# A change to a kernel

A Trainium2 kernel in Tile. Each change is traced through the code before it is run; then its result is given, and at the end why.

## The inputs

From the reference program:

~~~python
D_MODEL = 1024
BATCH = 1
SEQ = 512
DEPTH = 2
N_GROUPS = 4
GROUP_HEADS = 4
GROUP_WIDTH = D_MODEL // N_GROUPS
HEAD_DIM = GROUP_WIDTH // GROUP_HEADS
MIX_WIDTH = N_GROUPS * GROUP_WIDTH
CONV_WIDTH = 3
RWKV_DECAY_RANK = 64
RWKV_ICLR_RANK = 64
RWKV_GATE_RANK = 128
RWKV_GN_EPS = 64e-5
RET_CHUNK = 128
MLA_Q_RANK = 384
MLA_KV_RANK = 128
MLA_NOPE = 64
MLA_ROPE = 32
MLA_V = 64
ATTN_BLOCK = 128
D_FF = 2816
ROPE_BASE = 10000.0
NORM_EPS = 1e-6
MAX_POS_OFFSET = 4096
IN_SPLITS = (
    GROUP_WIDTH, GROUP_WIDTH, GROUP_WIDTH,
    GROUP_WIDTH, GROUP_WIDTH, GROUP_WIDTH,
    RWKV_DECAY_RANK, RWKV_DECAY_RANK,
    RWKV_ICLR_RANK, RWKV_ICLR_RANK,
    RWKV_GATE_RANK,
    GROUP_WIDTH, GROUP_WIDTH, GROUP_WIDTH, GROUP_WIDTH,
    MLA_Q_RANK, MLA_KV_RANK + MLA_ROPE,
)
IN_WIDTH = sum(IN_SPLITS)
kernel_name = 'hybrid_parallel_mixer_encoder'
~~~

The reference program's inputs, by name, type and shape:

~~~text
x: float32 [1, 512, 1024]
positions: int32 [1, 512]
ffn1_norm: float32 [2, 1024]
ffn1_w_gate: float32 [2, 1024, 2816]
ffn1_w_up: float32 [2, 1024, 2816]
ffn1_w_down: float32 [2, 2816, 1024]
mix_norm: float32 [2, 1024]
w_in: float32 [2, 1024, 3488]
w_out: float32 [2, 1024, 1024]
conv_w: float32 [2, 3, 256]
rwkv_w0_f: float32 [2, 256]
rwkv_w0_b: float32 [2, 256]
rwkv_w2_f: float32 [2, 64, 256]
rwkv_w2_b: float32 [2, 64, 256]
rwkv_a0_f: float32 [2, 256]
rwkv_a0_b: float32 [2, 256]
rwkv_a2_f: float32 [2, 64, 256]
rwkv_a2_b: float32 [2, 64, 256]
rwkv_g2: float32 [2, 128, 256]
rwkv_k_k: float32 [2, 256]
rwkv_k_a: float32 [2, 256]
rwkv_r_k: float32 [2, 4, 64]
rwkv_lnx_g: float32 [2, 256]
rwkv_lnx_b: float32 [2, 256]
ret_gn_g: float32 [2, 256]
mla_q_a_norm: float32 [2, 384]
mla_q_b: float32 [2, 384, 384]
mla_kv_a_norm: float32 [2, 128]
mla_kv_b: float32 [2, 128, 512]
ffn2_norm: float32 [2, 1024]
ffn2_w_gate: float32 [2, 1024, 2816]
ffn2_w_up: float32 [2, 1024, 2816]
ffn2_w_down: float32 [2, 2816, 1024]
final_norm: float32 [1024]
~~~

## The kernel

This version passes the check below. Parts that the changes do not touch are left out, as marked.

~~~python
import math
from contextlib import ExitStack
import numpy as np
import concourse.bass as bass
import concourse.tile as tile
from concourse import mybir
F32 = mybir.dt.float32
F32R = mybir.dt.float32r
I32 = mybir.dt.int32
AF = mybir.ActivationFunctionType
ALU = mybir.AluOpType
AX = mybir.AxisListType
P = 128
D = 1024
KD = D // P
T = 512
NT = T // P
L = 2
FF = 2816
NF = FF // P
HALF = NF // 2
W = 256
AHEAD = 4000
PIECE = 512
MLA_TAGS = (("mm", "mm", "mm"), ("mm", "mm", "mm"), ("b", "a", "mm"), ("b", "a", "mm"))
H = 4
N = 64
C = 64
NC = T // C
QR = 384
EPS = 1e-6
GN_EPS = 64e-5
C0 = math.exp(-0.5)
CX, CB, CC = 0, 256, 512
RR, RK, RV = 768, 1024, 1280
WD, AD, GD = 1536, 1664, 1792
TQ, TK, TV, TG = 1920, 2176, 2432, 2688
QA, CKV, KR = 2944, 3328, 3456
WOUT = [0, 1, 4, 5, 2, 3, 6, 7]
VEC = {}
# ... lines 41 to 54 left out
CON = {}
def _consts():
    p = np.arange(P)
    parts = []
    def add(name, a):
        a = np.asarray(a, np.float32).reshape(P, -1)
        CON[name] = (sum(x.shape[1] for x in parts), a.shape[1])
        parts.append(a)
    add("ident", np.eye(P))
    add("hm2", np.stack([p < 64, p >= 64], 1))
    add("ones", np.ones((P, 1)))
    s = np.zeros((P, P))
    for r in range(64):
        s[r, (r % 32)::32] = 1.0
    add("krsum", s)
    i64 = np.arange(64)
    row = (p % 64)[:, None]
    for par in range(2):
        f = [row <= i64, row < i64]
        b = [row >= i64, row > i64]
        add(f"gm{par}", np.concatenate((f + b[::-1]) if par == 0 else (f[::-1] + b), 1))
    add("nm", np.concatenate([row < i64, row > i64], 1))
    t = np.arange(T)
    add("sm", np.broadcast_to((t % C != 0), (P, T)))
    inv_r = (10000.0 ** (-np.arange(32) / 32)).astype(np.float32)
    inv_m = (10000.0 ** (-np.arange(16) / 16)).astype(np.float32)
    ir = inv_r[p % 32]
    im = inv_m[p % 16]
    one, zero = np.ones(P), np.zeros(P)
    sg_r = np.where(p % 64 < 32, -1.0, 1.0)
    add("rc", np.stack([ir, 0.25 * one, math.pi / 2 * one, one], 1))
    add("rs", np.stack([ir, zero, zero, sg_r], 1))
    is_cos = (p % 64) < 32
    sg_m = np.where(p % 32 < 16, -1.0, 1.0)
    add("mt", np.stack([im, np.where(is_cos, 0.25, 0.0), np.where(is_cos, math.pi / 2, 0.0),
                        np.where(is_cos, 1.0, sg_m)], 1))
    lg = np.log(1.0 - 2.0 ** (-5.0 - np.arange(H, dtype=np.float64)))
    kd = np.zeros((P, NT, H))
    for tt in range(NT):
        j = (tt % 2) * P + p
        e = (256 - j) if tt < 2 else j
        kd[:, tt, :] = np.exp(e[:, None] * lg[None])
    add("kd", kd)
    c = np.concatenate(parts, 1)
    big = []
    u = np.arange(384)
    for h in range(H):
        big.append(np.exp(lg[h] * np.abs(u[None] - 128 - p[:, None])))
    qd = np.zeros((P, 2, T))
    for j in range(2):
        for e in range(2):
            ex = np.where(t < 256, 256 - t, t - 256)
            qd[64 * e:64 * e + 64, j] = np.exp(ex * lg[2 * j + e])[None]
    big.append(qd.reshape(P, -1))
    return c.astype(np.float32), np.concatenate(big, 1).astype(np.float32)
_consts()
class K:
    NV, NFS = 19, 24
    def __init__(self, ctx, tc, I, out, dbg=None):
        self.ctx, self.tc, self.nc, self.I, self.out = ctx, tc, tc.nc, I, out
        self.dbg = dbg or {}
    def dump(self, name, ap):
        if name in self.dbg:
            self.nc.sync.dma_start(self.dbg[name], ap)
    def setup(self):
        tc, nc, I = self.tc, self.nc, self.I
        e = self.ctx.enter_context
        self.per = e(tc.tile_pool(name="per", bufs=1))
        self.ring = e(tc.tile_pool(name="ring", bufs=2))
        self.tmp = e(tc.tile_pool(name="tmp", bufs=2))
        self.psp = e(tc.tile_pool(name="ps", bufs=2, space=bass.MemoryType.PSUM))
        self.dr = e(tc.tile_pool(name="dr", bufs=2, space=bass.MemoryType.DRAM))
        per = self.per
        self.vec = per.tile([P, _vec_layout()], F32, name="vec")
        nc.sync.dma_start(self.vec, I["vec"])
        warm = self.tmp.tile([P, 1], F32, name="warm", bufs=1)
        nc.vector.memset(warm, 0.0)
        nc.scalar.activation(warm, warm, AF.Copy, scale=1.0)
        self.x = [self.ft(f"x{d}") for d in range(KD)]
        first = self.ring.tile([P, 2048], F32, name="w_raw", tag="w_raw", bufs=2)
        self.first = first
        for d in range(KD):
            nc.sync.dma_start(self.x[d], I["xT"][:, d, :])
            if d in (0, 3):
                q = 512 * (d // 3)
                nc.sync.dma_start(first[:, q:q + 512], I["gu1"][0, 0][:, q:q + 512])
        nc.sync.dma_start(first[:, 1024:2048], I["gu1"][0, 0][:, 1024:2048])
        self.con_t = per.tile([P, I["con"].shape[1]], F32, name="con_t")
        nc.sync.dma_start(self.con_t, I["con"])
        self.rc = per.tile([P, T], F32, name="rc")
        self.rs = per.tile([P, T], F32, name="rs")
        self.mt = per.tile([P, T], F32, name="mt")
    def vt(self, name, shape=(P, 2, T), dt=F32):
        return self.per.tile(list(shape), dt, name=name, tag="v", bufs=self.NV)
    def ft(self, name, shape=(P, T), dt=F32):
        return self.per.tile(list(shape), dt, name=name, tag="f", bufs=self.NFS)
    def ht(self, name, shape=(P, 2, T), dt=F32):
        return self.per.tile(list(shape), dt, name=name, tag="h", bufs=KD)
    def ps(self, name, tag, shape=(P, T)):
        return self.psp.tile(list(shape), F32, name=name, tag=tag, bufs={"mm": 3, "a": 2, "b": 3}[tag])
    def con(self, name):
        a, n = CON[name]
        return self.con_t[:, a:a + n]
    def v(self, name, l, j=0):
        c = VEC[(name, l)] + j
        return self.vec[:, c:c + 1]
    def rope_tables(self):
        nc, V, A = self.nc, self.nc.vector, self.nc.scalar
        M = 1.5 * 2.0 ** 23
# ... lines 164 to 170 left out
        for key, dst in (("rc", self.rc), ("rs", self.rs), ("mt", self.mt)):
# ... lines 172 to 181 left out
            V.tensor_scalar(ang, ang, -lim, None, ALU.max)
            A.activation(dst, ang, AF.Sin, scale=col(3))
    def rsqrt(self, out, ss, n, scale, eps, who="r", op=ALU.add):
        V = self.nc.vector
        v = self.tmp.tile([P, 16], F32, name="rq_v", tag="rq_v" + who)[:, :n]
        t = self.tmp.tile([P, 16], F32, name="rq_t", tag="rq_t" + who)[:, :n]
        r = self.tmp.tile([P, 16], F32, name="rq_r", tag="rq_r" + who)[:, :n]
        V.tensor_scalar(v, ss, scale, eps, ALU.mult, op)
        V.tensor_scalar(r.bitcast(I32), v.bitcast(I32), 1, None, ALU.logical_shift_right)
        V.tensor_scalar(r.bitcast(I32), r.bitcast(I32), -1.0, float(0x5f3759df), ALU.mult, ALU.add)
        for i in range(3):
            V.tensor_tensor(t, r, r, ALU.mult)
            V.scalar_tensor_tensor(t, t, -0.5, v, ALU.mult, ALU.mult)
            V.scalar_tensor_tensor(out if i == 2 else r, t, 1.5, r, ALU.add, ALU.mult)
    def bcast(self, ps, nat):
        for tt in range(NT):
            m = self.nc.tensor.matmul(ps[:, P * tt:P * tt + P], nat[:, tt:tt + 1].to_broadcast([P, P]),
                                      self.con("ident"), start=True, stop=True)
        return m
    def bcast2(self, ps, src, t):
        nc = self.nc
        nc.vector.tensor_copy(t.rearrange("p (t h n) -> p t h n", t=NT, h=2),
                              src.unsqueeze(3).to_broadcast([P, NT, 2, N]))
        for tt in range(NT):
            nc.tensor.transpose(ps[:, P * tt:P * tt + P], t[:, P * tt:P * tt + P], self.con("ident"))
    def norm_part(self, d, gain, l, square=True):
        nc, V, A = self.nc, self.nc.vector, self.nc.scalar
        x = self.x[d]
# ... lines 210 to 212 left out
        if gain == "final_norm":
            self.norm_square(d, True)
            o = self.ft("o")
            A.activation(o, x, AF.Copy, scale=self.v(gain, 0, d))
            self.xo.append(o)
            return
        hl = self.ht(f"xg{d}", dt=F32R)
        g = self.v(gain, l, d)
        A.activation(hl[:, 0], x, AF.Copy, scale=g)
        V.scalar_tensor_tensor(hl[:, 1], x, g, hl[:, 0].bitcast(F32), ALU.mult, ALU.subtract)
        self.xh.append(hl[:, 0])
        self.xl.append(hl[:, 1])
        if square:
            self.norm_square(d)
    def norm_square(self, d, last=False):
        nc, A, x = self.nc, self.nc.scalar, self.x[d]
        if d == 0:
            A.activation(self.acc, x, AF.Square)
        else:
            self.sq = self.ft("sq")
            A.activation(self.sq, x, AF.Square)
            if d < KD - 1 or not last:
                nc.gpsimd.tensor_tensor(self.acc, self.acc, self.sq, ALU.add)
    def norm_sum(self, last=False):
# ... lines 237 to 239 left out
        for i, a in enumerate((acc, self.sq)[:1 + last]):
            for tt in range(NT):
                c = NT * i + tt
                m = nc.tensor.matmul(ps[:, c:c + 1], a[:, P * tt:P * tt + P], self.con("ones"), start=True, stop=True)
        rn = self.tmp.tile([P, NT], F32, name="rn", tag="rn")
        ss = ps[:, 0:NT]
        if last:
            ss = self.tmp.tile([P, NT], F32, name="ss", tag="m_s2", bufs=1)
# ... lines 248 to 252 left out
    def norm_spread(self, last=False):
        nc, V = self.nc, self.nc.vector
        pb = self.ps("pb", "a")
        m = self.bcast(pb, self.rn)
        rb = self.tmp.tile([P, T], F32, name="rb", tag="rb", bufs=1)
        (nc.scalar.copy if last else V.tensor_copy)(rb, pb)
        self.rb, self.pb = rb, pb
        return m
    def split(self, raw, n, piece=1024):
        hi = self.ring.tile([P, 1152], F32R, name="w_hi", tag="w_hi", bufs=2)[:, :n]
        lo = self.ring.tile([P, 1152], F32R, name="w_lo", tag="w_lo", bufs=2)[:, :n]
        with self.tc.high_priority(offset=AHEAD):
            for a in range(0, n, piece):
                s = slice(a, min(a + piece, n))
                self.split_hi = self.nc.scalar.copy(hi[:, s], raw[:, s])
                self.nc.vector.tensor_tensor(lo[:, s], raw[:, s], hi[:, s].bitcast(F32), ALU.subtract)
        return hi, lo
    def load(self, src, n):
        raw = self.ring.tile([P, 2048], F32, name="w_raw", tag="w_raw", bufs=2)[:, :n]
        self.nc.sync.dma_start(raw, src)
        return raw
    def mm3(self, ps, hi, lo, xh, xl, start, stop):
        T_ = self.nc.tensor
        T_.matmul(ps, hi, xh, start=start, stop=False)
        T_.matmul(ps, hi, xl, start=False, stop=False)
        T_.matmul(ps, lo, xh, start=False, stop=stop)
    def ffn(self, l, which, then, between=None):
        nc, V, A = self.nc, self.nc.vector, self.nc.scalar
        wgu, wdn = self.I[f"gu{which}"], self.I[f"dn{which}"]
        for half in range(2):
            gh, gl = [], []
            for f in range(HALF):
# ... lines 285 to 290 left out
                for o, ps in ((0, pg), (1, pu)):
                    hi, lo = self.split(raw[:, 1024 * o:1024 * o + 1024], 1024, 512 if begin else 1024)
                    if begin and o == 1:
                        with self.tc.issue_after(self.split_hi.ins):
# ... lines 295 to 307 left out
                V.tensor_tensor(g, pu, s, ALU.mult)
                hl = self.vt(f"g{f}", dt=F32R)
                A.copy(hl[:, 0], g)
                V.tensor_tensor(hl[:, 1], g, hl[:, 0].bitcast(F32), ALU.subtract)
# ... lines 312 to 329 left out
WIN = {}
WIN_COLS = []
def _win_layout():
    for name, start, n in (("wd", WD, 1), ("ad", AD, 1), ("k", RK, 2), ("r", RR, 2), ("gd", GD, 1),
                           ("ckv", CKV, 1), ("qa", QA, 3), ("cc", CC, 2), ("cx", CX, 2), ("cb", CB, 2),
                           ("tq", TQ, 2), ("tk", TK, 2), ("tg", TG, 2)):
        WIN[name] = (len(WIN_COLS), n)
        for i in range(n):
            WIN_COLS.append(np.arange(start + P * i, start + P * i + P))
_win_layout()
class Mixers:
    def __init__(self, k, l):
        self.k, self.l = k, l
        self.nc, self.tc = k.nc, k.tc
    def run(self):
        k, l, nc = self.k, self.l, self.nc
        self.xs = xs = k.dr.tile([P, KD, T], F32, name="xs")
# ... lines 347 to 359 left out
        for j in range(2):
            self.y_split(j, self.yc[j], k.vt(f"ys{j}", dt=F32R))
        self.retention()
        self.rwkv_norm()
# ... lines 364 to 369 left out
    def x_back(self):
        k = self.k
        for d in range(0, KD, 2):
            t = k.vt("x2")
            for i in range(2):
                k.x[d + i] = t[:, i]
                self.nc.sync.dma_start(k.x[d + i], self.xs[:, d + i])
# ... lines 377 to 393 left out
    def proj_nat(self, src, n, dst):
        k, l = self.k, self.l
        pieces = []
        for o in range(2):
            if n == W and o == 1:
                raw = raw_[:, 4 * n:]
            else:
                raw_ = k.load(src[:, 4 * n * o:(4 * n * o + 4 * n) if n > W else 8 * n], 4 * n if n > W else 8 * n)
                raw = raw_[:, :4 * n]
            pieces.append(k.split(raw, 4 * n, 2 * n))
        mm = self.nc.tensor.matmul
        for tt in range(NT):
            ps = k.ps("pn", "mm")[:, 0:n]
            sl = slice(P * tt, P * tt + P)
            for d in range(KD):
                hi, lo = pieces[d // 4]
                q = slice(n * (d % 4), n * (d % 4) + n)
                mm(ps, k.xh[d][:, sl], hi[:, q], start=d == 0, stop=False)
                mm(ps, k.xh[d][:, sl], lo[:, q], start=False, stop=False)
                mm(ps, k.xl[d][:, sl], hi[:, q], start=False, stop=d == KD - 1)
            a = 0
            for o, w in dst(tt):
                self.nc.vector.tensor_scalar(o, ps[:, a:a + w], self.rn[:, tt:tt + 1], None, ALU.mult)
                a += w
    def y_split(self, i, y, hl):
        self.nc.scalar.copy(hl[:, 0], y)
        self.nc.vector.tensor_tensor(hl[:, 1], y, hl[:, 0].bitcast(F32), ALU.subtract)
        self.y[i] = hl
    def w_out(self, span, then=None):
        k, l, nc = self.k, self.l, self.nc
        for d in range(KD):
            a, b = span(d)
            raw = k.load(k.I["wo"][l, d][:, P * a:P * b], P * (b - a))
            hi, lo = k.split(raw, P * (b - a))
            ps = k.ps("po", "b" if then is None else "mm")
            for n in range(b - a):
                y = self.y[WOUT[a + n]]
# ... lines 431 to 434 left out
    def conv(self):
        k, l, nc, V = self.k, self.l, self.nc, self.nc.vector
        G = nc.gpsimd
# ... lines 438 to 459 left out
    def retention_in(self):
        k, l, nc, V, A, G = self.k, self.l, self.nc, self.nc.vector, self.nc.scalar, self.nc.gpsimd
        def roped(name, j, scale):
            ps = self.proj(name, j)
            t = k.ft("ro_t")
# ... lines 465 to 487 left out
        self.krn = krn = k.tmp.tile([P, NT, 64], F32, name="krn", bufs=1)
# ... lines 489 to 491 left out
    def retention(self):
        k, l, nc, V, A, G = self.k, self.l, self.nc, self.nc.vector, self.nc.scalar, self.nc.gpsimd
        mm = nc.tensor.matmul
# ... lines 495 to 497 left out
        for j in range(2):
            big = k.ring.tile([P, 2048], F32, name="ret_big", tag="w_raw", bufs=2)
# ... lines 500 to 522 left out
            for e in range(2):
                h = 2 * j + e
                r = slice(64 * e, 64 * e + 64)
                for c in range(2):
                    i = slice(256 * c, 256 * c + 256)
                    ms = k.ft("ret_ms")
                    ps = k.ps("ret_ps", "mm")
                    for s in range(2):
                        jt = 2 * c + s
                        mm(ps[:, 256 * s:256 * s + 256], kk[j][r, P * jt:P * jt + P], q[j][r, i], start=True, stop=True)
                    for s in range(2):
                        V.tensor_tensor(ms[:, 256 * s:256 * s + 256], ps[:, 256 * s:256 * s + 256],
                                        toe[e][:, 128 - 128 * s:384 - 128 * s], ALU.mult)
                    mm(po[r, i], st[r, N * (1 - c):N * (1 - c) + N], qd[r, i], start=True, stop=False)
                    for s in range(2):
                        jt = 2 * c + s
                        mm(po[r, i], vv(jt)[:, N * h:N * h + N], ms[:, 256 * s:256 * s + 256],
                           start=False, stop=s == 1)
            o, sq = k.ft("ret_o"), k.ft("ret_sq")
            V.tensor_tensor(o, po, self.rg[j], ALU.mult)
# ... lines 543 to 545 left out
    def retention_end(self):
        k, l, nc, V, A, G = self.k, self.l, self.nc, self.nc.vector, self.nc.scalar, self.nc.gpsimd
        mm = nc.tensor.matmul
        outs = self.ret
        sp = k.ps("ret_ss", "mm")
        for j, (_, sq) in enumerate(outs):
            for tt in range(NT):
                c = 8 * j + 2 * tt
                mm(sp[:, c:c + 2], sq[:, P * tt:P * tt + P], k.con("hm2"), start=True, stop=True)
        r = k.tmp.tile([P, 16], F32, name="r8", tag="r8", bufs=1)
        k.rsqrt(r, sp[:, 0:16], 16, 1.0 / N, EPS, "f")
        for j, (o, sq) in enumerate(outs):
# ... lines 558 to 560 left out
            k.dump(f"yret{j}_{l}", o)
            self.y_split(4 + j, o, k.vt(f"ys{4 + j}", dt=F32R))
    def latents(self):
        k, l, nc, V, A, G = self.k, self.l, self.nc, self.nc.vector, self.nc.scalar, self.nc.gpsimd
        mm = nc.tensor.matmul
        def latent(name, n):
            ts, acc = [], None
            for i in range(n):
                ps = self.proj(name, i)
                t = k.ft("m_lat")
                V.tensor_scalar(t, ps, k.v("qa_norm" if name == "qa" else "kv_norm", l, i), None, ALU.mult)
                sq = k.ft("m_sq")
                A.activation(sq, ps, AF.Square)
# ... lines 574 to 579 left out
    def latents_end(self):
        k, l, nc, V, A, G = self.k, self.l, self.nc, self.nc.vector, self.nc.scalar, self.nc.gpsimd
        mm = nc.tensor.matmul
        def latent(name, n):
            ts, acc = self.lat[name]
            sp = k.ps("m_ss", "mm")
            for tt in range(NT):
                mm(sp[:, tt:tt + 1], acc[:, P * tt:P * tt + P], k.con("ones"), start=True, stop=True)
            ss = k.tmp.tile([P, NT], F32, name="m_s2", tag="m_s2", bufs=1)
            V.tensor_tensor(ss, sp[:, 0:NT], self.rn, ALU.mult)
            V.tensor_tensor(ss, ss, self.rn, ALU.mult)
            f = k.tmp.tile([P, NT], F32, name=f"m_f{name}", bufs=1)
            k.rsqrt(f, ss, NT, 1.0 / (P * n), EPS, "f")
            V.tensor_tensor(f, f, self.rn, ALU.mult)
            return ts, f
        pk = k.ps("m_pkr", "mm")
        for tt in range(NT):
            nc.tensor.transpose(pk[0:64, P * tt:P * tt + P], self.krn[:, tt], k.con("ident"))
        kr = k.ft("m_kr")
        V.tensor_tensor(kr[0:64], pk[0:64], k.mt[0:64], ALU.mult)
# ... lines 600 to 603 left out
        pk = k.ps("m_pk", "mm")
        mm(pk, k.con("krsum")[0:64], kr[0:64], start=True, stop=True)
        self.krr = k.ft("m_krr")
        A.copy(self.krr, pk)
        self.qa, self.fq = latent("qa", 3)
        V.tensor_scalar(self.fq, self.fq, (64 + 32) ** -0.5, None, ALU.mult)
    def mla_in(self):
        k, l, nc, V, A = self.k, self.l, self.nc, self.nc.vector, self.nc.scalar
        mm = nc.tensor.matmul
# ... lines 613 to 615 left out
        for i in range(3):
            nc.sync.dma_start(wq[i], k.I["qb"][l, i])
        self.mv = v = k.ht("m_v", shape=(P, NT, W))
        for t in range(2):
            pv = k.ps("m_pv", "mm")
            for s in range(2):
                tt = 2 * t + s
                mm(pv[:, W * s:W * s + W], ckv[:, P * tt:P * tt + P], wkv[:, 256:512], start=True, stop=True)
            A.copy(v[:, 2 * t:2 * t + 2].rearrange("p a b -> p (a b)"), pv)
        self.kT, self.qT = [], []
        for j in range(2):
            kT = k.ht("m_kT")
            pk = k.ps("m_pkn", "mm")
            mm(pk, wkv[:, P * j:P * j + P], ckv, start=True, stop=True)
            for e in range(2):
                r, o = slice(64 * e, 64 * e + 64), slice(64 - 64 * e, 128 - 64 * e)
                A.copy(kT[r, e], pk[r])
                V.tensor_copy(kT[o, e], self.krr[o])
            self.kT.append(kT)
        for h in range(H):
# ... lines 636 to 639 left out
            if e == 0:
                qT = k.ht("m_qT")
            r, o = slice(64 * e, 64 * e + 64), slice(64 - 64 * e, 128 - 64 * e)
            V.tensor_tensor(qT[o, e], pq[o], k.mt[o], ALU.mult)
            A.copy(qT[r, e], pq[r])
            self.qT.append(qT[:, e])
    def mla(self, j):
        k, l, nc, V, A = self.k, self.l, self.nc, self.nc.vector, self.nc.scalar
        mm = nc.tensor.matmul
        ident = k.con("ident")
        fq, v = self.fq, self.mv
        for h in (2 * j, 2 * j + 1):
# ... lines 652 to 657 left out
            for qt in range(NT):
                sl = slice(P * qt, P * qt + P)
                sc = k.ps("m_sc", tag[0])
                mm(sc, qT[:, sl], kT, start=True, stop=True)
                sm = k.tmp.tile([P, 4], F32, name="sm", tag="sm", bufs=3)
                V.tensor_reduce(sm[:, 0:1], sc, AX.X, ALU.max)
                V.tensor_scalar(sm[:, 1:2], sm[:, 0:1], fq[:, qt:qt + 1], -1.0, ALU.mult, ALU.mult)
                p = pp[qt // 2][:, qt % 2]
                A.activation(p, sc, AF.Exp, bias=sm[:, 1:2], scale=fq[:, qt:qt + 1], accum_out=sm[:, 2:3])
                V.reciprocal(sm[:, 3:4], sm[:, 2:3])
                V.tensor_scalar(p, p, sm[:, 3:4], None, ALU.mult)
            pT = [k.ft("m_pT") for _ in range(NT)]
            for kt in range(NT):
                pt = k.ps("m_ptp", tag[1])
                for qt in range(NT):
                    nc.tensor.transpose(pt[:, P * qt:P * qt + P], pp[qt // 2][:, qt % 2, P * kt:P * kt + P], ident)
                (A.copy if kt % 2 else V.tensor_copy)(pT[kt], pt)
            po = k.ps("m_po", tag[2])
            r = slice(64 * e, 64 * e + 64)
            for kt in range(NT):
                mm(po[r], v[:, kt, N * h:N * h + N], pT[kt], start=kt == 0, stop=kt == NT - 1)
            (A.copy if e else V.tensor_copy)(y[r], po[r])
            if e:
                k.dump(f"ymla{j}_{l}", y)
                self.y_split(6 + j, y, k.vt(f"ys{6 + j}", dt=F32R))
    def rwkv_in(self):
        k, l, nc, V, A, G = self.k, self.l, self.nc, self.nc.vector, self.nc.scalar, self.nc.gpsimd
        mm = nc.tensor.matmul
        c4 = lambda ap: ap.rearrange("p (a b t) -> p a b t", b=2, t=C)
        KQ = self.KQ = {(d, j): k.vt(f"KQ{d}{j}", shape=(P, 4, 4, C)) for d in range(2) for j in range(2)}
        KB = self.KB = {(d, j): k.vt(f"KB{d}{j}", shape=(P, 4, 4, C)) for d in range(2) for j in range(2)}
        own = lambda t: t[:, :, 0::3, :]
        oth = lambda t: t[:, :, 1:3, :]
        Pd = self.Pd = k.tmp.tile([P, 2, 2, NC], F32, name="Pd", bufs=1)
        lr = k.vt("wd_ad")
        wd, ad = lr[:, 0], lr[:, 1]
        pw = self.proj("wd", 0)
        pa = self.proj("ad", 0, k.norm_sum, 0)
        kt, rt = k.vt("rk_k"), k.vt("rk_r")
        pk = self.proj("k", 0, k.norm_spread, 2)
        self.rn, self.rb = k.rn, k.rb
# ... lines 699 to 701 left out
        for name, t in (("k", kt), ("r", rt)):
            for j in range(2):
                ps = self.proj(name, j) if pk is None else pk
                pk = None
                V.tensor_tensor(t[:, j], ps, self.rb, ALU.mult)
        w2 = k.ft("w2")
        nc.sync.dma_start(w2, k.I["w2a2"][l])
        ka1 = k.tmp.tile([P, 2], F32, name="ka1", tag="ka1", bufs=1)
# ... lines 710 to 712 left out
        for d in range(2):
            fb = "fb"[d]
            row = slice(64 * d, 64 * d + 64)
            sg, a = k.vt("sg"), k.vt("a")
            for j in range(2):
                ps = k.ps("ps_w", "b")
                mm(ps, w2[row, P * j:P * j + P], wd[row], start=True, stop=True)
                A.activation(sg[:, j], ps, AF.Sigmoid, bias=k.v("w0_" + fb, l, j))
                ps = k.ps("ps_a", "a")
                mm(ps, w2[row, W + P * j:W + P * j + P], ad[row], start=True, stop=True)
                A.activation(a[:, j], ps, AF.Sigmoid, bias=k.v("a0_" + fb, l, j))
            sig.append((sg, a))
        sp = k.ps("kk_ss", "a")
        sq = k.vt("kk_sq")
        for j in range(2):
            A.activation(sq[:, j], kt[:, j], AF.Square, scale=k.v("k_k", l, j))
            for tt in range(NT):
                o = 4 * tt + 2 * j
                mm(sp[:, o:o + 2], sq[:, j, P * tt:P * tt + P], k.con("hm2"), start=True, stop=True)
        r = k.tmp.tile([P, 16], F32, name="kk_r", tag="kk_r", bufs=1)
        k.rsqrt(r, sp[:, 0:16], 16, 1.0, 1e-24, op=ALU.max)
        kkn = k.vt("kkn")
        for j in range(2):
            pb = k.ps("kk_pb", "ba"[j])
            k.bcast2(pb, r.rearrange("p (t h) -> p t h", h=H)[:, :, 2 * j:2 * j + 2], sq[:, j])
            V.scalar_tensor_tensor(kkn[:, j], kt[:, j], k.v("k_k", l, j), pb, ALU.mult, ALU.mult)
        self.vn2 = [k.ft("vn", shape=(P, 2, W)) for _ in range(2)]
        self.vn = lambda tt: self.vn2[tt in (0, 3)][:, tt // 2]
        self.proj_nat(k.I["wrv"][l], W, lambda tt: ((self.vn(tt), W),))
        ps = self.proj("gd", 0)
        gd, g2 = k.ft("gd"), k.ft("g2", shape=(P, W))
        nc.sync.dma_start(g2, k.I["g2"][l])
        V.tensor_tensor(gd, ps, self.rb, ALU.mult)
        A.activation(gd, gd, AF.Sigmoid)
        self.gn2 = [k.ft("gn", shape=(P, 2, W)) for _ in range(2)]
        self.gn = lambda tt: self.gn2[tt in (0, 3)][:, tt // 2]
        for tt in range(NT):
            ps = k.ps("ps_g", "a")
            mm(ps[:, 0:W], gd[:, P * tt:P * tt + P], g2, start=True, stop=True)
            A.copy(self.gn(tt), ps[:, 0:W])
        ksum = None
        for d in range(2):
            sg, a = sig[d]
            X = k.vt("X")
            m = k.con("sm")[:, 1:T]
            for j in range(2):
                if d == 0:
                    G.memset(X[:, j, T - 1:T], 0.0)
                    V.tensor_tensor_scan(X[:, j, 0:T - 1][:, ::-1], sg[:, j, 1:T][:, ::-1], m, 0.0, ALU.add, ALU.mult)
                else:
                    G.memset(X[:, j, 0:1], 0.0)
                    V.tensor_tensor_scan(X[:, j, 1:T], sg[:, j, 0:T - 1], m, 0.0, ALU.add, ALU.mult)
            G.tensor_tensor(sg, sg, X, ALU.add)
            A.activation(Pd[:, d], sg[:, :, (0 if d == 0 else C - 1)::C], AF.Exp, scale=-C0)
            E2 = k.vt("E2")
            A.activation(E2, X, AF.Exp, scale=-C0)
            A.activation(X, X, AF.Exp, scale=C0)
            A.activation(sg, sg, AF.Exp, scale=C0)
            kd = k.vt("kdir")
            for j in range(2):
                V.tensor_scalar(kd[:, j], a[:, j], k.v("k_a", l, j), ka1[:, j:j + 1], ALU.mult, ALU.add)
# ... lines 774 to 780 left out
            if d == 0:
                ksum = kd
            else:
                G.tensor_tensor(ksum, ksum, kd, ALU.add)
        self.rt, self.ksum = rt, ksum
    def rwkv_inverse(self):
        k, l, nc, V, A, G = self.k, self.l, self.nc, self.nc.vector, self.nc.scalar, self.nc.gpsimd
        mm = nc.tensor.matmul
        KQ, KB = self.KQ, self.KB
        NR = self.NR = [k.vt(f"NR{d}", shape=(P, 16, C)) for d in range(2)]
        nm = k.con("nm").rearrange("p (d c) -> p d c", d=2)
        for d in range(2):
            for e in range(2):
                r = slice(64 * e, 64 * e + 64)
                ps = k.ps("psN", "ba"[e], (P, 4, 2, C))
                for i in range(4):
                    for q in range(2):
                        b = 2 - q
                        for j in range(2):
                            mm(ps[64 * q:64 * q + 64, i, j, :], KB[d, j][r, i, b, :], KQ[d, j][r, i, b, :],
                               start=True, stop=True)
                V.tensor_tensor(NR[d].rearrange("p (i j e) c -> p e i j c", j=2, e=2)[:, e], ps,
                                nm[:, d:d + 1].unsqueeze(2).to_broadcast([P, 4, 2, C]), ALU.mult)
        s1 = k.dr.tile([P, 1024], F32, name="s1")
        s2 = k.dr.tile([P, 1024], F32, name="s2")
        s3 = k.dr.tile([P, 1024], F32, name="s3")
        blk = lambda s, d, q, b: s.rearrange("(d u q b) (s t) -> d q b s u t", d=2, q=2, b=2, t=32)[d, q, b]
        rows = lambda q, b: slice(64 * q + 32 * b, 64 * q + 32 * b + 32)
        Nb, Lb = k.vt("Nb", shape=(P, 1024)), k.vt("Lb", shape=(P, 1024))
        for d in (1, 0):
            for q in range(2):
                for b in range(2):
                    nc.sync.dma_start(blk(s1, d, q, b), NR[d][rows(q, b), :, 32 * b:32 * b + 32])
            if d == 1:
                nc.sync.dma_start(Lb[64:128], s1[64:128])
                A.copy(Nb[64:128], Lb[64:128, ::-1])
            else:
                nc.sync.dma_start(Nb[0:64], s1[0:64])
        Rb = k.vt("Rb", shape=(P, 32, 32))
        Rf = Rb.rearrange("p a b -> p (a b)")
        G.memset(Rb, 0.0)
        G.memset(Rf[:, 0:1024:33], 1.0)
        N3 = Nb.rearrange("p (a b) -> p a b", b=32)
        tmpR = k.vt("tmpR", shape=(P, 1024))
        for t in range(31, 0, -1):
            n = 32 - t
            tm = tmpR[:, 0:t * n].rearrange("p (a b) -> p a b", b=n)
            V.tensor_tensor(tm, N3[:, 0:t, t:t + 1].to_broadcast([P, t, n]),
                            Rb[:, t:t + 1, t:].to_broadcast([P, t, n]), ALU.mult)
            V.tensor_tensor(Rb[:, 0:t, t:], Rb[:, 0:t, t:], tm, ALU.subtract)
        V.tensor_copy(Lb[64:128, ::-1], Rf[64:128])
# ... lines 832 to 834 left out
        nc.sync.dma_start(s3, tmpR)
        ry = k.vt("RT_Y1", shape=(P, 2, 16, 32))
        RT, Y1 = ry[:, 0], ry[:, 1]
        for q in range(2):
            for b in range(2):
                for d in range(2):
                    nc.sync.dma_start(NR[d][rows(q, b), :, 32 * b:32 * b + 32], blk(s2, d, q, b))
                nc.sync.dma_start(RT[rows(q, b)], blk(s3, b, q, b))
        ps = k.ps("psY", "b", (P, 16, 32))
        for q in range(2):
            for d in range(2):
                ra, rb = rows(q, d), rows(q, 1 - d)
                for u in range(16):
                    mm(ps[rb, u, :], NR[d][ra, u, 32 * (1 - d):32 * (1 - d) + 32], RT[ra, u, :], start=True, stop=True,
                       tile_position=(ra.start, rb.start))
        V.tensor_copy(Y1, ps)
        ps = k.ps("psR", "a", (P, 16, 32))
        for q in range(2):
            for d in range(2):
                ra, rb = rows(q, d), rows(q, 1 - d)
                for u in range(16):
                    mm(ps[ra, u, :], Y1[rb, u, :], NR[d][rb, u, 32 * (1 - d):32 * (1 - d) + 32], start=True, stop=True,
                       tile_position=(rb.start, ra.start))
        for q in range(2):
            for d in range(2):
                ra = rows(q, d)
                o = NR[d][ra, :, 32 * (1 - d):32 * (1 - d) + 32]
                if q:
                    V.tensor_scalar(o, ps[ra], -1.0, None, ALU.mult)
                else:
                    A.activation(o, ps[ra], AF.Copy, scale=-1.0)
    def rwkv_bonus(self):
        k, l, nc, V, A = self.k, self.l, self.nc, self.nc.vector, self.nc.scalar
        mm = nc.tensor.matmul
        rt, ksum = self.rt, self.ksum
        sp = k.ps("bo_ps", "a")
        for j in range(2):
            V.scalar_tensor_tensor(rt[:, j], rt[:, j], k.v("r_k", l, j), ksum[:, j], ALU.mult, ALU.mult)
            for tt in range(NT):
                o = 4 * tt + 2 * j
                mm(sp[:, o:o + 2], rt[:, j, P * tt:P * tt + P], k.con("hm2"), start=True, stop=True)
        self.bon = k.tmp.tile([P, 16], F32, name="bon", bufs=1)
        A.copy(self.bon, sp[:, 0:16])
    def rwkv_chain(self):
        k, l, nc, V, A, G = self.k, self.l, self.nc, self.nc.vector, self.nc.scalar, self.nc.gpsimd
        mm = nc.tensor.matmul
        ident = k.con("ident")
        KQ, KB, NR, Pd, vn = self.KQ, self.KB, self.NR, self.Pd, self.vn
        Yn = k.vt("Yn", shape=(P, NT, W))
        seen = set()
        Sd = [None, None]
        SD = k.vt("Sd", shape=(P, 2, 2, 2, P))
        G.memset(SD, 0.0)
        for i in range(NC):
            if i == 4:
                with self.tc.issue_after(last.ins):
                    self.rwkv_bonus()
            cs = (i, NC - 1 - i)
            kb = lambda d, j: KB[d, j][:, cs[d] // 2, 2 * (cs[d] % 2):2 * (cs[d] % 2) + 2, :].rearrange("p s t -> p (s t)")
            kq = lambda d, j: KQ[d, j][:, cs[d] // 2, 2 * (cs[d] % 2):2 * (cs[d] % 2) + 2, :].rearrange("p s t -> p (s t)")
            Gm = k.vt("Gm", shape=(P, 2, 2, 2, P))
            gm = k.con(f"gm{i % 2}").rearrange("p (d c) -> p d c", d=2).unsqueeze(2).to_broadcast([P, 2, 2, P])
            for e in range(2):
                r = slice(64 * e, 64 * e + 64)
                pg = k.ps("psG", "a", (P, 2, 2, P))
                for d in range(2):
                    for j in range(2):
                        mm(pg[:, d, j], kb(d, j)[r], kq(d, j)[r], start=True, stop=True)
                V.tensor_tensor(Gm[:, e], pg, gm, ALU.mult)
            for d in range(2):
                c = cs[d]
                c_next = c + 1 if d == 0 else c - 1
                par, ip = c % 2, c // 2
                hv = sv = slice(64 * par, 64 * par + 64)
                hu = su = slice(64 - 64 * par, 128 - 64 * par)
                wk = k.vt(f"ch{d}", shape=(P, 4, W))
                VU, Zs = wk[:, 0], wk[:, 1]
                G.tensor_copy(VU[hv], vn(ip)[hv])
                bank = k.ps(f"zy{d}", "b")
                zy = bank[:, 0:W]
                if i > 0:
                    for j in range(2):
                        mm(zy[:, P * j:P * j + P], kq(d, j), Sd[d][:, j], start=j == 0, stop=False)
                for h in range(H):
                    o = slice(N * h, N * h + N)
                    mm(zy[hu, o], Gm[hv, h % 2, d, h // 2, su], VU[hv, o], start=i == 0 and h == 0, stop=h == H - 1)
                (V.tensor_copy if d == 0 else A.copy)(Zs[hu], zy[hu])
                for h in range(H):
                    o = slice(N * h, N * h + N)
                    mm(zy[hu, o], NR[d][hu, 4 * ip + h, :], Zs[hu, o], start=True, stop=True)
                if d == 0:
                    V.tensor_scalar(VU[hu], zy[hu], -1.0, None, ALU.mult)
                else:
                    A.activation(VU[hu], zy[hu], AF.Copy, scale=-1.0)
                if i < NC - 1:
                    pt = k.ps("psT", "a")
                    for j in range(2):
                        nc.tensor.transpose(pt[:, P * j:P * j + P], kb(d, j), ident)
                    Kn = wk[:, 2]
                    A.copy(Kn, pt[:, 0:W])
                    PS = wk[:, 3].rearrange("p (j c) -> p j c", j=2)
                    pS = bank[:, W:2 * W].rearrange("p (j c) -> p j c", j=2)
                    for j in range(2):
                        mm(pS[:, j], Kn[:, P * j:P * j + P], VU[:, P * j:P * j + P], start=i == 0,
                           stop=True, skip_group_check=True)
                    Sn = SD[:, d, i % 2]
                    if i > 0:
                        G.tensor_tensor(PS, Sd[d], Pd[:, d, :, c_next:c_next + 1].to_broadcast([P, 2, P]), ALU.mult)
                    for j in range(2):
                        for e in range(2):
                            r = slice(64 * e, 64 * e + 64)
                            pc = Pd[r, d, j, c_next:c_next + 1]
                            if i == 0:
                                V.tensor_scalar(Sn[r, j, r], pS[r, j, r], pc, None, ALU.mult)
                            else:
                                V.scalar_tensor_tensor(Sn[r, j, r], pS[r, j, r], pc, PS[r, j, r], ALU.mult, ALU.add)
                    Sd[d] = Sn
                for h in range(H):
                    o = slice(N * h, N * h + N)
                    last = mm(zy[hv, o], Gm[:, h % 2, d, h // 2, sv], VU[:, o], start=i == 0 and h == 0,
                              stop=h == H - 1)
                if c in seen:
                    V.tensor_tensor(Yn[hv, ip], zy[hv], Yn[hv, ip], ALU.add)
                else:
                    (V.tensor_copy if d == 0 else A.copy)(Yn[hv, ip], zy[hv])
                    seen.add(c)
        self.Yn = Yn
    def rwkv_norm(self):
        k, l, nc, V, A, G = self.k, self.l, self.nc, self.nc.vector, self.nc.scalar, self.nc.gpsimd
        Yn, self.yn = self.Yn, []
        lg = k.vt("lg", shape=(P, 2, W))
        nc.sync.dma_start(lg, k.I["lnx"][l:l + 1].partition_broadcast(P)[:, 0])
        hn = lambda ap: ap.rearrange("p t (h n) -> p t h n", h=H)
        bc = lambda ap: ap.rearrange("p (t h) -> p t h", h=H).unsqueeze(3).to_broadcast([P, 2, H, N])
        row = lambda ap: ap.unsqueeze(1).to_broadcast([P, 2, W])
        for g, (t0, step) in enumerate(((1, 1), (0, 3))):
            tts = slice(t0, t0 + step + 1, step)
            yt = Yn[:, tts]
            st = k.tmp.tile([P, 24], F32, name="gn_st", tag="gn_st")
            s3 = lambda i: st[:, 8 * i:8 * i + 8]
            wk, wk2 = k.vt("gn_wk", shape=(P, 2, 2, W)), k.vt("gn_wk2", shape=(P, 2, 2, W))
            yc, sq, bv = wk[:, 0], wk[:, 1], wk2[:, 0]
            G.tensor_tensor(hn(bv), hn(self.vn2[g]), self.bon.rearrange("p (t h) -> p t h", h=H)[:, tts].unsqueeze(3)
                            .to_broadcast([P, 2, H, N]), ALU.mult)
            G.tensor_tensor(bv, bv, row(lg[:, 1]), ALU.add)
            V.tensor_reduce(s3(0).rearrange("p (t h) -> p t h", h=H), hn(yt), AX.X, ALU.add)
            V.tensor_scalar(s3(0), s3(0), 1.0 / N, None, ALU.mult)
            V.tensor_tensor(hn(yc), hn(yt), bc(s3(0)), ALU.subtract)
            A.activation(sq, yc, AF.Square)
            V.tensor_reduce(s3(1).rearrange("p (t h) -> p t h", h=H), hn(sq), AX.X, ALU.add)
            G.tensor_tensor(yc, yc, row(lg[:, 0]), ALU.mult)
            k.rsqrt(s3(2), s3(1), 8, 1.0 / N, GN_EPS)
            V.tensor_tensor(hn(yc), hn(yc), bc(s3(2)), ALU.mult)
            V.tensor_tensor(yc, yc, bv, ALU.add)
            V.tensor_tensor(yc, yc, self.gn2[g], ALU.mult)
            self.yn.append((yc, t0, step))
    def rwkv_out(self):
        k, l, nc = self.k, self.l, self.nc
        ident = k.con("ident")
        py = [k.ps(f"py{j}", "mm") for j in range(2)]
        for yc, t0, step in self.yn:
            for n in range(2):
                o = P * (t0 + n * step)
                for j in range(2):
                    nc.tensor.transpose(py[j][:, o:o + P], yc[:, n, P * j:P * j + P], ident)
        for j in range(2):
            k.dump(f"yrwkv{j}_{l}", py[j])
            self.y_split(2 + j, py[j], k.vt(f"yw{j}", dt=F32R))
def body(tc, I, out, dbg=None, layers=L):
    with ExitStack() as ctx:
        k = K(ctx, tc, I, out, dbg)
        k.setup()
        for d in range(KD):
            k.norm_part(d, "ffn1_norm", 0, square=False)
        for l in range(layers):
            k.ffn(l, 1, ("mix_norm", l), between=k.rope_tables if l == 0 else None)
            Mixers(k, l).run()
            k.ffn(l, 2, ("ffn1_norm", l + 1) if l < layers - 1 else ("final_norm", 0))
        k.norm_sum(last=True)
        k.norm_spread(last=True)
        for d in range(KD):
            if d in (2, 5):
                k.nc.gpsimd.tensor_tensor(k.x[d], k.xo[d], k.rb, ALU.mult)
            else:
                k.nc.vector.tensor_tensor(k.x[d], k.xo[d], k.pb, ALU.mult)
            k.nc.sync.dma_start(out[:, d, :], k.x[d])
def pack(i):
    a = {k: np.asarray(v) for k, v in i.items()}
    vec = np.zeros((P, _vec_layout()), np.float32)
    def put(name, l, v):
        v = v.reshape(-1, P).T
        c = VEC[(name, l)]
        vec[:, c:c + v.shape[1]] = v
    for l in range(L):
        for n in ("ffn1_norm", "mix_norm", "ffn2_norm"):
# ... lines 1030 to 1036 left out
    put("final_norm", 0, a["final_norm"])
    con, big = _consts()
    def ktile(w):
        return w.reshape(w.shape[:-2] + (w.shape[-2] // P, P, w.shape[-1])).swapaxes(-3, -2)
    r = {"xT": ktile(a["x"][0].T), "pos": a["positions"].reshape(1, T), "vec": vec, "con": con, "big": big}
    for f in (1, 2):
        gu = np.stack([a[f"ffn{f}_w_gate"], a[f"ffn{f}_w_up"]], 1)
# ... lines 1044 to 1064 left out
    for h in range(H):
        nope = np.arange(96 * h, 96 * h + 64)
        ro = np.arange(96 * h + 64, 96 * h + 96)
        sw = np.concatenate([ro[16:], ro[:16]])
        qc += [nope, ro, sw] if h % 2 == 0 else [ro, sw, nope]
    r["qb"] = a["mla_q_b"][:, :, np.concatenate(qc)].reshape(L, 3, P, T)
    kv = a["mla_kv_b"].reshape(L, P, H, 2, N)
    r["kvb"] = kv.transpose(0, 1, 3, 2, 4).reshape(L, P, T)
    return {k: np.ascontiguousarray(v) for k, v in r.items()}
def kernel(**inputs):
    import concourse.bacc as bacc
    from concourse.bass_utils import run_bass_kernel_spmd
    arrays = pack(inputs)
    nc = bacc.Bacc("TRN2", target_bir_lowering=False, num_devices=1)
    I = {k: nc.dram_tensor(k, v.shape, mybir.dt.from_np(v.dtype), kind="ExternalInput").ap()
         for k, v in arrays.items()}
    out = nc.dram_tensor("out", (P, KD, T), F32, kind="ExternalOutput").ap()
    with tile.TileContext(nc, schedule_with_timeline_sim=True) as tc:
        body(tc, I, out)
    r = run_bass_kernel_spmd(nc, [arrays], core_ids=[0])
# ... lines 1085 to 1087 left out
~~~

## The check

Each version is built for the chip and then run in the instruction-level simulator with its race detector on. The run must end, and the outputs must be finite and agree with the reference within bounds. A version can fail by a data race, a semaphore race, a deadlock, NaN or inf, wrong values, a read of memory that it has not written, or a refusal by the build. The simulator fills memory that was never written with NaN and refuses most reads of bytes that still belong to an earlier tile. Tile gives a tile its slot at its first write; tiles of one tag take their slots in the order in which the code first writes them, while other ready work may be reordered; a deadlock over slots is found when the kernel is built.

## Change 1, to the kernel above

~~~diff
--- before.py
+++ after.py
@@ -883,8 +883,7 @@
         Yn = k.vt("Yn", shape=(P, NT, W))
         seen = set()
         Sd = [None, None]
-        SD = k.vt("Sd", shape=(P, 2, 2, 2, P))
-        G.memset(SD, 0.0)
+        SD = k.vt("Sd", shape=(P, 2, 2, 2, N))
         for i in range(NC):
             if i == 4:
                 with self.tc.issue_after(last.ins):
@@ -913,8 +912,9 @@
                 bank = k.ps(f"zy{d}", "b")
                 zy = bank[:, 0:W]
                 if i > 0:
-                    for j in range(2):
-                        mm(zy[:, P * j:P * j + P], kq(d, j), Sd[d][:, j], start=j == 0, stop=False)
+                    for h in range(H):
+                        r = slice(64 * (h % 2), 64 * (h % 2) + 64)
+                        mm(zy[:, N * h:N * h + N], kq(d, h // 2)[r], Sd[d][r, h // 2], start=h == 0, stop=False)
                 for h in range(H):
                     o = slice(N * h, N * h + N)
                     mm(zy[hu, o], Gm[hv, h % 2, d, h // 2, su], VU[hv, o], start=i == 0 and h == 0, stop=h == H - 1)
@@ -932,22 +932,19 @@
                         nc.tensor.transpose(pt[:, P * j:P * j + P], kb(d, j), ident)
                     Kn = wk[:, 2]
                     A.copy(Kn, pt[:, 0:W])
-                    PS = wk[:, 3].rearrange("p (j c) -> p j c", j=2)
-                    pS = bank[:, W:2 * W].rearrange("p (j c) -> p j c", j=2)
-                    for j in range(2):
-                        mm(pS[:, j], Kn[:, P * j:P * j + P], VU[:, P * j:P * j + P], start=i == 0,
-                           stop=True, skip_group_check=True)
+                    pS = bank[:, W:W + 2 * N].rearrange("p (j c) -> p j c", j=2)
+                    for h in range(H):
+                        o = slice(N * h, N * h + N)
+                        r = slice(64 * (h % 2), 64 * (h % 2) + 64)
+                        mm(pS[r, h // 2], Kn[:, o], VU[:, o], start=i == 0, stop=True, skip_group_check=True)
                     Sn = SD[:, d, i % 2]
-                    if i > 0:
-                        G.tensor_tensor(PS, Sd[d], Pd[:, d, :, c_next:c_next + 1].to_broadcast([P, 2, P]), ALU.mult)
-                    for j in range(2):
-                        for e in range(2):
-                            r = slice(64 * e, 64 * e + 64)
-                            pc = Pd[r, d, j, c_next:c_next + 1]
-                            if i == 0:
-                                V.tensor_scalar(Sn[r, j, r], pS[r, j, r], pc, None, ALU.mult)
-                            else:
-                                V.scalar_tensor_tensor(Sn[r, j, r], pS[r, j, r], pc, PS[r, j, r], ALU.mult, ALU.add)
+                    pc = Pd[:, d, :, c_next:c_next + 1].to_broadcast([P, 2, N])
+                    if i == 0:
+                        V.tensor_tensor(Sn, pS, pc, ALU.mult)
+                    else:
+                        t = wk[:, 3, 0:2 * N].rearrange("p (j c) -> p j c", j=2)
+                        V.tensor_tensor(t, pS, Sd[d], ALU.add)
+                        V.tensor_tensor(Sn, t, pc, ALU.mult)
                     Sd[d] = Sn
                 for h in range(H):
                     o = slice(N * h, N * h + N)
~~~

### Trace

1. The diff, hunk by hunk.
 - State tile `SD`: shape (P,2,2,2,P) becomes (P,2,2,2,N), tag "v", and its Pool memset goes.
 - Inter-chunk product: two matmuls with K=128 and 128 output columns become four matmuls with K=64 and 64 output columns, into `zy = bank[:, 0:W]`, tag "b".
 - State product: `pS` shrinks from bank columns 256..511 to 256..383. It is written by four matmuls into partition halves `r`.
 - State update: the Pool product `PS` and the per-half Vector ops become one or two Vector ops over [P,2,N], with a temporary in `wk[:, 3, 0:2 * N]`.

2. Does the smaller `SD` fit and index correctly? It holds 2*2*2*64 = 512 floats per partition, below the 2*512 = 1024 floats of the largest other "v" tiles, so the slot size does not grow. `SD[:, d, i % 2]` is [P,2,64]. `Sd[d][r, h // 2]` is [64,64]. Shapes agree with their uses.

3. Does losing the memset leave unwritten bytes to be read? It made the off-diagonal blocks zero for the K=128 product. At i=0, `V.tensor_tensor(Sn, pS, pc, ALU.mult)` writes all [P,2,64] of `SD[:, d, 0]`. At i=1 the readers are the kq matmuls and `V.tensor_tensor(t, pS, Sd[d], ALU.add)`, both on parity 0, and then `SD[:, d, 1]` is written in full. At i=2 parity 1 is read and parity 0 rewritten. At i=7 the guard `i < NC - 1` stops the update, and parity 0, written at i=6, is read. Every read byte has a writer, and no off-diagonal block exists any more.

4. Is all of `pS` written before the full-width Vector read? For h=0, `r` is 0..63 and `h // 2` is 0. For h=1, 64..127 and 0. For h=2, 0..63 and 1. For h=3, 64..127 and 1. Together they cover [P,2,64]. `Kn[:, o]` is [128,64] and `VU[:, o]` is [128,64], giving a [64,64] output. The operands span partitions 0..127, so the row tile is the whole array and only the column tile varies: 0 or 64.

5. Do the accumulation bits in the bank survive the narrower groups? Take i=3. The h=0 kq matmul has `start=h == 0` and writes partitions 0..127, clearing the bank's bits on all four quadrants. h=1..3 then find clear bits and overwrite columns 64..255. The Gm products add on `hu`. The NR products have start=True on `hu` only, so the bits on `hv` stay set for the final `last` group, which adds with start=False. The `pS` columns are still clear after the kq start, so start=False there overwrites.
 At i=0 no kq group runs. The four `pS` matmuls each carry start=True. h=2 clears bits on 0..63 again but leaves the h=0 data, and nothing accumulates onto it. `zy[hv]` then begins with `start=i == 0 and h == 0`. The flags hold on both trips.

6. Is the algebra the same? Before, the diagonal block was pS*pc + Sd*Pd with the same `c_next` factor in both terms. Now it is (pS + Sd)*pc. `Pd[:, d, :, c_next:c_next + 1]` gives each partition and j its own factor, as the old slice by `r` and j did. For zy, head h = 2j+e formerly took rows 64e of block j into columns 128j+64e. Now `kq(d, h // 2)[r]` times `Sd[d][r, h // 2]` goes to column 64h, the same place. Values agree up to rounding.

7. Are the new Vector operands legal? `pS` is the sole PSUM input of these ops, and `Sd[d]`, `t` and `pc` are SBUF operands from partition 0. Output is fp32 SBUF. `wk[:, 3]` had `PS` before and has no other user. Pool no longer touches the state, and no Pool op receives PSUM.

8. Next, array placement of the new kq matmuls. The lines are `r = slice(64 * (h % 2), 64 * (h % 2) + 64)` and `mm(zy[:, N * h:N * h + N], kq(d, h // 2)[r], Sd[d][r, h // 2], start=h == 0, stop=False)`. At i=1, d=0:
 - h=0: operands on partitions 0..63, row tile 0, output partitions 0..127, columns 0..63.
 - h=1: operands on partitions 64..127, row tile 64, output partitions 0..127, columns 64..127.
 - h=2: row tile 0, columns 128..191.
 - h=3: row tile 64, columns 192..255.
 All four land in `bank`, one 2 KiB PSUM bank, on all four quadrants. Can adjacent ones be in flight together, and does anything hold them apart?

9. Ordering between them: all are TensorE instructions, and none reads what another of the four wrote, so no cross-engine dependency makes h=1 wait for h=0. The Trainium skill, "TensorE: Matmul & The Clock Gate", says matmuls on different row groups run concurrently with starts about 4 ns apart. "PSUM — Partial Sum Buffer" says different row tiles must not access one bank at the same time, that software must synchronise them, and that such writes into one bank × quadrant raise the collision error, or give wrong sums for very narrow outputs. Here each output is 64 fp32 columns wide. Disjoint columns do not help, since the conflict is by bank and quadrant. The dependency tracking leaves two TensorE writes in queue order only, which covers everything except row tiles.

10. Does the bank already meet this pattern in the printed code? The old kq products were K=128, one row tile. `Gm[hv...]` into `zy[hu]` keeps one row tile for all four heads. The NR products on row tile `hu` come after `Zs[hu]` is copied from `zy[hu]` by Vector or Scalar, so a real wait separates them from the `hv` row tile. The `last` group has K=128 and uses all rows. Elsewhere, `psG` takes a fresh tile per e, `psN` uses "ba"[e] so each row half has its own bank, and `psY` and `psR` give each row tile its own output quadrant. The diff introduces the first unseparated pair.

11. A second pair appears after the kq group: h=3 uses row tile 64, and the first Gm product uses `hv`. For d=0, i=2, c=2, par=0, so `hv` is 0..63 and the output is `zy[64:128]`. If Gm and VU are ready, that product can also run beside h=3 in the same bank. The pair inside the kq loop needs no such timing, as both halves of `Sd[d]` come from one Vector instruction.

12. Slots: `bank` still takes one "b" tile per d, `wk` one "v" tile, `SD` one "v" tile, and first-write order changes only in `SD`, now first written by the i=0 Vector update after Gm and ch0. With 19 "v" slots and SD's allocation always needed, nothing makes ch0's release depend on SD being absent. Whether the full count of live "v" tiles has room rests partly on unseen lines, but the count is not increased.

13. Weighing: indexing, initialisation, flags and algebra close. The fault that remains is met first at i=1, d=0, in the h=0/h=1 pair: two row tiles write one bank and the same quadrants with nothing ordering them. It recurs on every trip with i > 0. The forecast is a PSUM bank conflict reported as a data race. The doubt is whether the detector models row-tile concurrency between two TensorE writes.

Verdict before the run: it fails with a data race (chance of passing: 17 in 100).

### Result

The version failed with a data race.

~~~text
PsumBankConflict: PSUM bank conflict (core 0): PE WRITE(zy0_3442) and the earlier PE WRITE(zy0_3442) both use PSUM bank 4, partitions 0-31, and nothing orders them: the earlier instruction is PE instruction #2460 and engine PE is only synchronized with PE instructions through #2442. PSUM collision: two Tensor Engine matmuls from different row tiles (stationary operands at SBUF partitions 0 and 64, tiling mode 64x128) write the same PSUM bank quadrant (partitions 0-127 and 0-127) without ordering. The PE array runs different row tiles of one tiling mode concurrently; on trn2 this is NRT error 1004 (PSUM_COLLISION) at 4 or more fp32 columns per matmul and silently wrong sums at 1-2 columns.
Prior Instruction I-3443 :  PE Matmult out=[dt.float32@zy0_3442_set:[[512, 128], [1, 64]]] in=[dt.float32@Sd_3359_set:[[512, 64], [1, 64]], dt.float32@KQ00_2514_set+128:[[1024, 64], [1, 128]]] start_tensor_calc=True stop_tensor_calc=False tile_size=(64, 128) tile_position=(0, 0) 
Current Instruction I-3444 :  PE Matmult out=[dt.float32@zy0_3442_set+64:[[512, 128], [1, 64]]] in=[dt.float32@Sd_3359_set+32768:[[512, 64], [1, 64]], dt.float32@KQ00_2514_set+65664:[[1024, 64], [1, 128]]] start_tensor_calc=False stop_tensor_calc=False tile_size=(64, 128) tile_position=(64, 0) 
~~~

## Trying a fix

Steps 8 and 9 found this: I-3443 and I-3444 are heads 0 and 1 of the K=64 `kq` loop, row tiles 0 and 64, both in bank 4. A repair needs one row tile; masking the narrow state with `hm2` allows K=128, which also removes step 11's pair.

~~~diff
--- before.py
+++ after.py
@@ -884,5 +884,6 @@
         seen = set()
         Sd = [None, None]
-        SD = k.vt("Sd", shape=(P, 2, 2, 2, N))
+        SD = k.vt("Sd", shape=(P, 2, 4, 2, N))
+        hm = k.con("hm2").unsqueeze(1).unsqueeze(3).to_broadcast([P, 2, 2, N])
         for i in range(NC):
             if i == 4:
@@ -913,7 +914,7 @@
                 zy = bank[:, 0:W]
                 if i > 0:
-                    for h in range(H):
-                        r = slice(64 * (h % 2), 64 * (h % 2) + 64)
-                        mm(zy[:, N * h:N * h + N], kq(d, h // 2)[r], Sd[d][r, h // 2], start=h == 0, stop=False)
+                    for j in range(2):
+                        mm(zy[:, P * j:P * j + P], kq(d, j), SD[:, d, 2 + j].rearrange("p e n -> p (e n)"),
+                           start=j == 0, stop=False)
                 for h in range(H):
                     o = slice(N * h, N * h + N)
@@ -946,4 +947,5 @@
                         V.tensor_tensor(t, pS, Sd[d], ALU.add)
                         V.tensor_tensor(Sn, t, pc, ALU.mult)
+                    V.tensor_tensor(SD[:, d, 2:4], Sn.unsqueeze(2).to_broadcast([P, 2, 2, N]), hm, ALU.mult)
                     Sd[d] = Sn
                 for h in range(H):
~~~

Both `kq` products use all 128 rows again, so no two row tiles meet in the bank. The mask writes every byte of the spread state, zeros included, without a memset; the state and its update stay narrow and off Pool. `SD` grows to 1024 floats, which one "v" slot holds. The single spread buffer is rewritten only after its readers, through `VU` and `pS`. The remaining risks are the broadcast shapes and a fault hidden behind the first; both look small. Chance of passing: 88 in 100.

The patched version passed the check.

The pass confirms that the patched kernel builds, meets no bank conflict and gives values within bounds; it was not run on a chip. The patch cures the fault: both `kq` products use one row tile. The try's "no two row tiles meet in the bank" says too much: the Gm products use row tile `hv` and the NR products row tile `hu` in that bank, but the copy to `Zs[hu]` orders them. "A repair needs one row tile" is too strict as well, because a wait between the row tiles, or a bank for each, would also keep them apart. It gives up the K=64 products, multiplies zeros again, returns `SD` to 1024 floats and adds a Vector product per update. The narrow update and Pool's absence from it stay. No printed line shows another place to mend.

## Why change 1 failed

By the message and the Trainium skill's PSUM page, different row tiles of one tiling mode of the array run concurrently and must not write one bank × quadrant unordered. Queue order alone does not separate them.

Before the change, zeros off the diagonal let each `kq` product contract over all 128 partitions, so those products had only one row tile.

A run on a chip would meet the fault too: the page measured the collision error at four or more fp32 columns, and these matmuls have 64.

The trace in hindsight. Steps 8 and 9 decided it and hold. The first run settles step 13's doubt, since the detector does model row-tile concurrency. It also settles step 12's doubt about unseen "v" tiles as far as building goes, because the program was built and simulated.

Step 11's second pair was not tested alone. The message limits concurrency to "one tiling mode", and the Gm product writes 64 partitions where the K=64 `kq` product writes 128, so the step's "can also run beside h=3" stays unproven. The patched version lacks that pair, because its `kq` product uses every row.

The flags of step 5 for `pS` and the algebra of step 6 for the state update remain in the patched version, whose values agree with the reference.

To carry over. When matmuls come to use different row tiles, as when a K=128 matmul over zero-padded blocks is split into K=64 matmuls on alternating partition halves, check whether two from different row tiles write the same PSUM bank and quadrant with no wait between them; disjoint columns do not separate row tiles.
